# Order of k-pairs, and the choice of seven-product pairs, in the gate projection of the per-layer embedding

A Trainium2 kernel in Tile, reviewed for correctness before it was run.

## The reference

~~~python
import math, functools
import jax, jax.numpy as jnp
from jax import lax
import numpy as np
D_MODEL = 4096
BATCH = 1
SEQ = 256
DEPTH = 1
CHUNK = 64
LEFT_CHUNKS = 8
BAND = LEFT_CHUNKS + 1
ATT_WIDTH = D_MODEL // 2
CONV_WIDTH = D_MODEL - ATT_WIDTH
N_HEADS = 16
HEAD_DIM = ATT_WIDTH // N_HEADS
MAX_REL = 256
CONV_K = 31
PLE_DIM = 256
EPS = 1e-6
NEG_INF = -1e30
IN_COLS = 4 * ATT_WIDTH + 3 * CONV_WIDTH
kernel_name = "hymba_chunked_attn_conformer_conv_block"
def rms_norm(x, g):
    xf = x.astype(jnp.float32)
    y = xf * lax.rsqrt(jnp.mean(xf * xf, axis=-1, keepdims=True) + EPS)
    return (y * g.astype(jnp.float32)).astype(x.dtype)
def layer_norm(x, g, b):
    xf = x.astype(jnp.float32)
    mu = jnp.mean(xf, axis=-1, keepdims=True)
    xc = xf - mu
    var = jnp.mean(xc * xc, axis=-1, keepdims=True)
    y = xc * lax.rsqrt(var + EPS) * g.astype(jnp.float32) + b.astype(jnp.float32)
    return y.astype(x.dtype)
def rel_bias(table):
    i = np.arange(CHUNK)[:, None, None]
    j = np.arange(BAND)[None, :, None]
    k = np.arange(CHUNK)[None, None, :]
    dist = (LEFT_CHUNKS - j) * CHUNK + i - k
    idx = np.clip(dist, -MAX_REL, MAX_REL) + MAX_REL
    return table[:, idx].astype(jnp.float32)
def chunked_attention(q, k, v, table):
    B, T, H, Dh = q.shape
    NC = T // CHUNK
    qc = (q * (Dh ** -0.5)).reshape(B, NC, CHUNK, H, Dh)
    pad = ((0, 0), (LEFT_CHUNKS * CHUNK, 0), (0, 0), (0, 0))
    kc = jnp.pad(k, pad).reshape(B, NC + LEFT_CHUNKS, CHUNK, H, Dh)
    vc = jnp.pad(v, pad).reshape(B, NC + LEFT_CHUNKS, CHUNK, H, Dh)
    s = jnp.stack(
        [jnp.einsum('bcqhd,bckhd->bhcqk', qc, kc[:, j:j + NC],
                    preferred_element_type=jnp.float32) for j in range(BAND)],
        axis=4)
    s = s + rel_bias(table)[None, :, None]
    valid = (np.arange(NC)[:, None] - LEFT_CHUNKS + np.arange(BAND)[None, :]) >= 0
    s = jnp.where(valid[None, None, :, None, :, None], s, NEG_INF)
    pr = jax.nn.softmax(s.reshape(B, H, NC, CHUNK, BAND * CHUNK), axis=-1)
    pr = pr.reshape(B, H, NC, CHUNK, BAND, CHUNK).astype(v.dtype)
    o = functools.reduce(
        lambda acc, t: acc + t,
        [jnp.einsum('bhcqk,bckhd->bcqhd', pr[:, :, :, :, j], vc[:, j:j + NC]) for j in range(BAND)])
    return o.reshape(B, T, H * Dh)
def conv_module(a, g, w_dw, b_dw, ln_g, ln_b, w_pw, b_pw):
    u = a * jax.nn.sigmoid(g)
    u = jnp.pad(u, ((0, 0), (CONV_K - 1, 0), (0, 0)))
    u = lax.conv_general_dilated(
        u, w_dw[:, None, :], window_strides=(1,), padding='VALID',
        dimension_numbers=('NWC', 'WIO', 'NWC'),
        feature_group_count=CONV_WIDTH) + b_dw
    u = jax.nn.silu(layer_norm(u, ln_g, ln_b))
    return u @ w_pw + b_pw
def setup_inputs(seed: int = 0) -> dict:
    key = jax.random.key(seed)
    ks = jax.random.split(key, 20)
    n = jax.random.normal
    f = jnp.float32
    return {
        "x": n(ks[0], (BATCH, SEQ, D_MODEL), f),
        "p": n(ks[1], (DEPTH, BATCH, SEQ, PLE_DIM), f),
        "norm_in_g": 1.0 + 0.05 * n(ks[2], (DEPTH, D_MODEL), f),
        "w_in": n(ks[3], (DEPTH, D_MODEL, IN_COLS), f) * D_MODEL ** -0.5,
        "rel_table": 0.1 * n(ks[4], (DEPTH, N_HEADS, 2 * MAX_REL + 1), f),
        "w_dw": n(ks[5], (DEPTH, CONV_K, CONV_WIDTH), f) * CONV_K ** -0.5,
        "b_dw": 0.02 * n(ks[6], (DEPTH, CONV_WIDTH), f),
        "conv_ln_g": 1.0 + 0.05 * n(ks[7], (DEPTH, CONV_WIDTH), f),
        "conv_ln_b": 0.02 * n(ks[8], (DEPTH, CONV_WIDTH), f),
        "w_pw": n(ks[9], (DEPTH, CONV_WIDTH, CONV_WIDTH), f) * CONV_WIDTH ** -0.5,
        "b_pw": 0.02 * n(ks[10], (DEPTH, CONV_WIDTH), f),
        "attn_out_g": 1.0 + 0.05 * n(ks[11], (DEPTH, ATT_WIDTH), f),
        "conv_out_g": 1.0 + 0.05 * n(ks[12], (DEPTH, CONV_WIDTH), f),
        "w_out": n(ks[13], (DEPTH, D_MODEL, D_MODEL), f) * D_MODEL ** -0.5,
        "ple_norm_g": 1.0 + 0.05 * n(ks[14], (DEPTH, D_MODEL), f),
        "w_ple_gate": n(ks[15], (DEPTH, D_MODEL, D_MODEL), f) * D_MODEL ** -0.5,
        "b_ple_gate": 0.02 * n(ks[16], (DEPTH, D_MODEL), f),
        "w_ple": n(ks[17], (DEPTH, PLE_DIM, D_MODEL), f) * PLE_DIM ** -0.5,
        "final_g": 1.0 + 0.05 * n(ks[18], (D_MODEL,), f),
    }
def reference(x, p, norm_in_g, w_in, rel_table, w_dw, b_dw, conv_ln_g, conv_ln_b,
              w_pw, b_pw, attn_out_g, conv_out_g, w_out, ple_norm_g, w_ple_gate,
              b_ple_gate, w_ple, final_g):
    B, T, _ = x.shape
    h = x
    for i in range(DEPTH):
        xn = rms_norm(h, norm_in_g[i])
        proj = xn @ w_in[i]
        q, k, v, z_a, a_c, g_c, z_c = jnp.split(
            proj, np.cumsum([ATT_WIDTH] * 4 + [CONV_WIDTH] * 2)[:6].tolist(), axis=-1)
        shp = (B, T, N_HEADS, HEAD_DIM)
        y_a = chunked_attention(q.reshape(shp), k.reshape(shp), v.reshape(shp), rel_table[i])
        y_a = rms_norm(y_a, attn_out_g[i]) * jax.nn.silu(z_a)
        y_c = conv_module(a_c, g_c, w_dw[i], b_dw[i], conv_ln_g[i], conv_ln_b[i], w_pw[i], b_pw[i])
        y_c = rms_norm(y_c, conv_out_g[i]) * jax.nn.silu(z_c)
        h = h + jnp.concatenate([y_a, y_c], axis=-1) @ w_out[i]
        gate = jax.nn.sigmoid(rms_norm(h, ple_norm_g[i]) @ w_ple_gate[i] + b_ple_gate[i])
        h = h + gate * (p[i] @ w_ple[i])
    return rms_norm(h, final_g)
_drawn_inputs = setup_inputs
def setup_inputs(seed=0):
    import zlib
    import numpy as np
    out = dict(_drawn_inputs(seed))
    spreads = {}
    factors = {'b_dw': 3.814,
     'conv_ln_g': 2.827,
     'conv_ln_b': 8.0,
     'b_pw': 5.087,
     'attn_out_g': 3.434,
     'conv_out_g': 3.451,
     'ple_norm_g': 27.21,
     'b_ple_gate': 64.0}
    for name, (base, spread) in spreads.items():
        noise = np.random.default_rng([zlib.crc32(name.encode()), seed]).standard_normal(out[name].shape)
        drawn = base * np.exp(spread * noise) if base else spread * noise
        out[name] = __import__('jax').numpy.asarray(drawn.astype(out[name].dtype))
    for name, factor in factors.items():
        out[name] = (out[name] * factor).astype(out[name].dtype)
    return out
~~~

## The kernel before

This version passed the check below.

Parts that the change does not touch are left out, as marked.

~~~python
from collections import deque
from contextlib import ExitStack, contextmanager
from functools import partial
import concourse.bass as bass
import concourse.tile as tile
from concourse import mybir
from concourse.masks import make_identity
from concourse._compat import with_exitstack
F32 = mybir.dt.float32
F32R = mybir.dt.float32r
AF = mybir.ActivationFunctionType
ALU = mybir.AluOpType
AX = mybir.AxisListType
P = 128
NB = 512
KC = 2
WARM = (5, 3, 2)
EPS = 1e-6
NEG = -1e30
@with_exitstack
def hybrid_block(
    ctx: ExitStack,
# ... lines 23 to 43 left out
):
    nc = tc.nc
    _, T, D = x.shape
    NH = T // P
    AW = attn_out_g.shape[1]
    CW = conv_out_g.shape[1]
    H = rel_table.shape[1]
    HD = AW // H
    TAPS = w_dw.shape[1]
    PAD = TAPS - 1
    PLE = p.shape[3]
    KD = D // P
    KCW = CW // P
    GH = NB // HD
    MAXR = (rel_table.shape[2] - 1) // 2
    assert HD == P and NH == 2
    sides = [tc.nc.default_side, bass.opposite_side(tc.nc.default_side)]
    def pool(name, bufs, stack=ctx, side=0, **kw):
        return stack.enter_context(tc.tile_pool(name=name, bufs=bufs, side=sides[side], **kw))
# ... lines 63 to 73 left out
    def tmp_psum():
        return ps_tmp.tile([P, 512], F32, tag="tmp", name="tmp_ps")
    pin = tc.keep_in_program_order
    gin_rows = spool.tile([KD, P], F32, tag="s", name="gin_rows")
# ... lines 78 to 81 left out
    x_first = act.tile([P, NH, NB], F32, tag="act", name="xin")
# ... lines 83 to 88 left out
    w_first = [wpool.tile([P, 2, NB], F32, tag="w", name="wt") for _ in range(2)]
# ... lines 90 to 96 left out
    idle = spool.tile([P, NB], mybir.dt.bfloat16, tag="pT", name="idle")
    nc.vector.memset(idle, 0.0)
    idle_out = cpool.tile([P, 1], F32, name="idle_out")
# ... lines 100 to 105 left out
    ident = cpool.tile([P, P], F32, name="ident")
    make_identity(nc, ident)
    mean_w = spool.tile([P, P], F32, name="mean_w", bufs=1)
    nc.gpsimd.memset(mean_w, 1.0 / CW)
    mhalf = cpool.tile([P, NH], F32, name="mhalf")
# ... lines 111 to 117 left out
    g_in = cpool.tile([P, KD], F32, name="g_in")
    pin(nc.vector.tensor_copy(g_in, gin_ps[:, :KD]))
    def big_tile(pool=None):
        return (pool or big).tile([P, 4, 2, T], F32R, tag="big", name="big_t")
# ... lines 122 to 147 left out
    def weight_parts(w, col, k0, kc, tiles=None):
        wt = wpool.tile([P, KC, NB], F32, tag="w", name="wt")
# ... lines 150 to 154 left out
    def part_tiles():
        return [wpool.tile([P, KC, NB], F32R, tag=tag, name=tag, bufs=3) for tag in ("wh", "wl")]
# ... lines 157 to 168 left out
    def high_and_minus(wt):
        wh = wpool.tile([P, KC, NB], F32R, tag="wh", name="wh", bufs=3)
        nc.scalar.copy(wh, wt)
        low = spool.tile([P, KC, NB], F32R, tag="stage", name="low")
# ... lines 173 to 193 left out
    def product(w, col, lhs, kblocks, pool=None, tag="acc", fills=2):
        acc = [
            (pool or ps_acc).tile([P, NB], F32, tag=tag, name=f"acc{h}") for h in range(NH)
# ... lines 197 to 205 left out
    def sum_rows():
        return [spool.tile([P, NB], F32, tag="row", name="comb", bufs=3) for _ in range(2)]
# ... lines 208 to 242 left out
    def comb_tile(combs, n_kept=0):
        if len(combs) < D // NB // 2 - 1 + n_kept:
            combs.append(big_tile(more))
        else:
            combs.append(keep.tile([P, 4, 2, T], F32R, tag="comb", name="comb_t"))
# ... lines 248 to 259 left out
    def pair_parts(src):
        tiles = [upool.tile([P, 2, NB], F32R, tag=tag, name=tag) for tag in ("uh", "ul")]
        return parts_of(src, 2, tiles)[0]
    def units(text):
# ... lines 264 to 266 left out
        ]
    dense = units("1 0* 3 2* 5 4* 6* 7 8* 9 10* 11 12* 14* 13 15")
    denser = units("1 0* 3 2* 5 4* 13* 7- 6*- 8* 10*- 9 12* 14* 11 15")
    first = units("0 1 3 5 7 9 11 13 15 2* 8 4* 10 6* 12 14")
    early = units("1 3 5 0+ 7 9 2+ 11 13 4+ 15 8 6+ 10 12 14")
# ... lines 272 to 279 left out
    final = units("1 0* 3 2* 5 4* 6* 7 8* 9 10* 12* 11 13 14 15")
    late = units("1 3 5 7 9 11 13 15 0* 2 4* 6 8* 10* 12 14")
    def spare_places(tiles):
        return [[t[:, 0, q, P:] for q in range(2)] for t in tiles]
# ... lines 284 to 292 left out
    ):
        c = [[ps_acc.tile([P, NB], F32, tag="acc", name=f"acc{h}{j}") for j in range(2)] for h in range(NH)]
# ... lines 295 to 341 left out
        def sums_ahead(n):
            for m in range(n, min(n + 3, len(order))):
                if order[m][1] != "+" or m in sums:
                    continue
                ua = sums[m] = upool.tile([P, 2, NB], F32, tag="u", name="ua")
# ... lines 347 to 361 left out
        for n, (pair, seven, by_dma) in enumerate(order):
# ... lines 363 to 367 left out
            for k in range(2):
                wt = wpool.tile([P, 2, NB], F32, tag="w", name="wt")
# ... lines 370 to 396 left out
            if begins:
                for name in ("P1", "P5", "P7", "P6"):
                    helper[name] = ps_tmp.tile([P, NB], F32, tag="tmp", name=f"acc_{name}")
# ... lines 400 to 406 left out
            else:
                ua = ub = upool.tile([P, 2, NB], F32, tag="u", name="ua")
# ... lines 409 to 419 left out
            if seven == "*" and not sums:
                ub = upool.tile([P, 2, NB], F32, tag="u", name="ub")
# ... lines 422 to 444 left out
            if begins:
                tc.add_manual_dep(
# ... lines 447 to 457 left out
    QUARTERS = ((0, 0), (1, 0), (0, 1), (1, 1))
# ... lines 459 to 464 left out
    def sum_tiles(*homes):
        homes = homes or (dict(tag="stage"),) * 2
        t = [spool.tile([P, NH, NB], F32, name="z", **kw) for kw in homes]
# ... lines 468 to 484 left out
    def square_sum(dst, src, scale=1.0):
        junk = spool.tile([P, NB], mybir.dt.bfloat16, tag="junk", name="junk", bufs=1)
        to = junk.rearrange("q (g d) -> q g d", d=src.shape[2]) if len(src.shape) == 3 else junk[:, : src.shape[1]]
        return nc.scalar.activation(to, src, AF.Square, scale=scale, accum_out=dst)
    def rstd_of(partial, n, name):
        r = cpool.tile([P, partial.shape[1]], F32, name=name)
# ... lines 491 to 493 left out
    ssq_x = cpool.tile([P, NH, D // NB], F32, name="ssq_x")
    xT = []
    xS = {}
    for c in range(0, 4, 2):
        if c:
            t = upool.tile([P, 4, 2, T], F32R, tag="big", name="big_t", bufs=1)
        else:
            t = keep.tile([P, 4, 2, T], F32R, tag="comb", name="comb_t")
        xS.update({2 * c: (t, 0), 2 * c + 2: (t, 2)})
    r_x = cpool.tile([P, NH], F32, name="r_x")
    def combinations(c, then=lambda ins: None):
        rest = []
        def begin():
            rows = spool.tile([P, 2, NB], F32, tag="stage", name="comb")
# ... lines 508 to 511 left out
    def first_pairs(add):
        xin, weights, made = [x_first], [w_first], {}
        n_x = D // NB
        def load(n):
            weights.append([])
            for k in range(2):
                t = wpool.tile([P, 2, NB], F32, tag="w", name="wt")
                pin(nc.sync.dma_start(t, two_columns(w_in0, 2 * first[n][0] + k, o_a, o_g - o_a)))
                weights[n].append(t)
            if n < n_x:
                t = act.tile([P, NH, NB], F32, tag="act", name="xin")
# ... lines 523 to 593 left out
    prm_rows = spool.tile([n_rows, P], F32, tag="s", name="prm_rows")
    DWC = 4
    DWR = TAPS * KCW // DWC
    dw_rows = spool.tile([DWR, DWC, P], F32, tag="hd", name="dw_rows", bufs=5)
# ... lines 598 to 605 left out
    prm = cpool.tile([P, n_rows], F32, name="prm")
    ln_g, ln_b, bdw, ga, gc, gp = (prm[:, a : a + n] for a, (_, n) in zip(at, rows))
    dw = spool.tile([P, KCW, TAPS], F32, name="dw", bufs=1)
# ... lines 609 to 637 left out
    def comb_place(where, tag, **kw):
        return where.tile([P, 2, 2, T], F32R, tag=tag, name="comb_x", **kw), 0
# ... lines 640 to 644 left out
    def glu_conv(c):
# ... lines 646 to 658 left out
        uT = spool.tile([P, 4, T], F32, tag="hd", name="uT", bufs=5)
# ... lines 660 to 672 left out
        cv = act.tile([P, 4, T], F32, tag="act", name="cv")
# ... lines 674 to 678 left out
    def layer_norm_swish():
# ... lines 680 to 685 left out
        def stat(key, m, scale=1.0):
            st[key] = cpool.tile([P, T], F32, tag="ln_stat", name=key)
# ... lines 688 to 708 left out
        def variance(s):
# ... lines 710 to 716 left out
            st["r"] = cpool.tile([P, NH], F32, name="r_ln")
# ... lines 718 to 756 left out
    ssq_a = cpool.tile([P, NH, AW // NB], F32, name="ssq_a")
# ... lines 758 to 772 left out
    def attention(g):
        qT, kT, v, bias = qs[g], ks.pop(g), vs.pop(g), biases.pop(g)
        y = qT.rearrange("q g (h d) -> q h g d", h=NH)
        for hd in range(GH):
# ... lines 777 to 779 left out
            s = spool.tile([P, P + T], F32, tag="s", name="s")
            nm = spool.tile([P, NH], F32, tag="nm", name="nm")
            den = spool.tile([P, NH], F32, tag="den", name="den")
# ... lines 783 to 797 left out
            pT = spool.tile([P, 3 * P], F32, tag="pT", name="pT")
# ... lines 799 to 812 left out
    def hd_tile(name):
        return spool.tile([P, GH, T], F32, tag="hd", name=name, bufs=5)
# ... lines 815 to 827 left out
    def queries_of(g, st):
        qs[g] = act.tile([P, GH, T], F32, tag="act", name="qT")
# ... lines 830 to 844 left out
    def open_late():
        nonlocal more
        first_sums.close()
        more = pool("more", 4)
    n_g = H // GH
    assert n_g == CW // NB == 4
    glu_conv(0)
    glu_conv(1)
    load_bias(0)
    heads((o_q, 0), (o_k, 0))
    heads((o_v, 0), (o_v, 1))
    attention(0)
    glu_conv(2)
    load_bias(1)
    heads((o_q, 1), (o_k, 1))
    attention(1)
    glu_conv(3)
    moved = comb_place(spool, "hd", bufs=5)
    nc.scalar.copy(moved[0], xS[10][0])
    xS[10] = moved
    load_bias(2)
    heads((o_q, 2), (o_k, 2))
    heads((o_q, 3), (o_v, 2), order=early_six, fills=six_fills)
    attention(2)
    layer_norm_swish()
    load_bias(3)
    heads((o_k, 3), (o_v, 3), order=norm, fills=norm_fills, after_sevens=open_late)
    attention(3)
    r_a = rstd_of(ssq_a, AW, "r_a")
    def broadcast_row(src, n0, n, **kw):
        kw = kw or dict(tag="row", bufs=3)
        t = spool.tile([P, n], F32, name="row", **kw)
        nc.sync.dma_start(
            t, bass.AP(tensor=src.tensor, offset=src.offset + n0, ap=[[0, P], [1, n]])
        )
        return t
    fill(len(later))
    point = units("1 3 4 5 0* 6 2* 7"), units("0 1 2 3 4 5 6 7")
    uC = {}
    for c in range(2):
        uC[2 * c] = act.tile([P, 2, 2, T], F32R, tag="act", name="comb_u"), 0
        scratch = spool.tile([P, 2, NB], F32, tag="stage", name="comb")
        combine_again(*uC[2 * c], uS[c], 0, (scratch[:, 0], scratch[:, 1]))()
    first_scratch.close()
    spool = upool = pool("lpool", 2, side=1)
    y_c = []
    ssq_c = cpool.tile([P, NH, CW // NB], F32, name="ssq_c")
    for c0, order in zip(range(0, CW // NB, 2), point):
        row = broadcast_row(b_pw, c0 * NB, 2 * NB, tag="stage")
        rows = [row[:, j * NB : (j + 1) * NB] for j in range(2)]
        ys, z = [], []
        def y_tiles():
            ys.extend(act.tile([P, NH, NB], F32, tag="act", name="y_c") for _ in range(2))
        def on_helpers(helper):
            y_tiles()
            z.extend([ys[j][:, h, :] for j in range(2)] for h in range(NH))
            tt(z[0][0], helper["P1"], rows[0], ALU.add)
            helper_sums(helper, z)
            for h, j in QUARTERS[1:]:
                tt(z[h][j], z[h][j], rows[j], ALU.subtract if j else ALU.add)
        acc = mixed_product(w_pw[0], c0 * NB, uS, uC, order, on_helpers)
        if not z:
            y_tiles()
        for h, j in QUARTERS:
            y = ys[j][:, h, :]
            if z:
                tt(y, acc[h][j], y, ALU.subtract if j else ALU.add)
            else:
                tt(y, acc[h][j], rows[j], ALU.add)
            square_sum(ssq_c[:, h, c0 + j : c0 + j + 1], y)
        y_c.extend(ys)
    nc.scalar.activation(idle_out, ssq_c[:, 0, 1:2], AF.Silu)
    r_c = rstd_of(ssq_c, CW, "r_c")
    xS = [xS[0][0]]
    for c in range(2, D // NB):
        if c % 2 == 0:
            comb_tile(xS, 1)
        combine_again(xS[c // 2], 2 * (c % 2), xT[c], 0, sum_rows())()
    combine_into_places(13, xT)
    def gated(ys, c0, col, r_y, order, ahead):
        z = []
        def on_helpers(helper):
            z.extend(sum_tiles()[1])
            nc.scalar.copy(z[0][0], helper["P1"])
            helper_sums(helper, z)
        acc = mixed_product(w_in0, col + c0 * NB, xT, xS, order, on_helpers, ahead=ahead, fills=(2,))
        for h, j in QUARTERS:
            zz, y = z[h][j], ys[c0 + j][:, h]
            tt(zz, acc[h][j], zz, ALU.subtract if j else ALU.add)
            nc.scalar.activation(zz, zz, AF.Silu, scale=r_x[:, h : h + 1])
            if len(y.shape) == 3:
                zz = zz.rearrange("q (g d) -> q g d", d=HD)
            later.append(partial(stt, y, y, r_y[:, h : h + 1], zz, ALU.mult, ALU.mult))
    def before_last(make):
        return lambda pair: make(0) if pair == dense[-1][0] else None
    yT, yS = [], []
    def y_ahead(pair):
        while len(yT) < min(pair // 2 + 2, D // NB):
            c = len(yT)
            if c == D // NB - 2:
                fill(len(later))
            y, g, at = (y_a[c], ga, 4 * c) if c < len(y_a) else (y_c[c - len(y_a)], gc, 4 * (c - len(y_a)))
            operand(
                y, g[:, at : at + 4], c, yT, yS, None if c else more, combined=c < D // NB - 1
            )
        if pair == late[9][0]:
            rest = []
            later.append(
                lambda: rest.append(combine_again(yS[-1], 2, yT[-1], 0, sum_rows()))
            )
            later.append(lambda: rest.pop()())
    for ys, o_z, r_y in ((y_a, o_za, r_a), (y_c, o_zc, r_c)):
        for c0 in range(0, len(ys), 2):
            last = ys is y_c and c0 + 2 == len(ys)
            gated(
                ys, c0, o_z, r_y, denser,
                before_last(y_ahead) if last else None,
            )
    hs, hT, hS = [], [], []
    pT = []
    def embedding():
        pin = spool.tile([P, NH, PLE], F32, tag="row", name="pin", bufs=3)
        nc.sync.dma_start(pin, p[0, 0].rearrange("(h q) n -> q h n", q=P))
        pT.append(big_tile(more))
        for b, pt in enumerate(transposed(pin, range(PLE // P))):
            split_from_psum(pT[0], b, pt, 1.0)
    def h_ahead(pair):
        while len(hT) < min(pair // 2 + 2, D // NB):
            c = len(hT)
            operand(hs[c], gp[:, 4 * c : 4 * c + 4], c, hT, hS)
            if len(hT) == D // NB:
                embedding()
    ssq_h = cpool.tile([P, NH, D // NB], F32, name="ssq_h")
    for c0 in range(0, D // NB, 2):
        for j in range(2):
            hc = act.tile([P, NH, NB], F32, tag="act", name="hc")
            c = c0 + j
            nc.sync.dma_start(
                hc, x[0, :, c * NB : (c + 1) * NB].rearrange("(h q) n -> q h n", q=P)
            )
            hs.append(hc)
        def on_helpers(helper):
            _, z = sum_tiles()
            h00, h01, h10, h11 = (hs[c0 + j][:, h, :] for h in range(NH) for j in range(2))
            tt(h00, helper["P1"], h00, ALU.add)
            helper_sums(helper, z)
            tt(h01, h01, z[0][1], ALU.subtract)
            tt(h10, h10, z[1][0], ALU.add)
            tt(h11, h11, z[1][1], ALU.subtract)
        acc = mixed_product(
            w_out[0], c0 * NB, yT, yS, denser if c0 else late, on_helpers,
            ahead=y_ahead if c0 == 0 else before_last(h_ahead) if c0 + 2 == D // NB else None,
            fills=(2,),
        )
        for h, j in QUARTERS:
            hc = hs[c0 + j][:, h, :]
            tt(hc, acc[h][j], hc, ALU.add)
            later.append(partial(square_sum, ssq_h[:, h, c0 + j : c0 + j + 1], hc))
        if c0 == 0:
            combine_into_places(13, yT)
    fill(len(later))
    r_h = rstd_of(ssq_h, D, "r_h")
    n_f = D // NB
    ssq_f = cpool.tile([P, NH, n_f + 2], F32, name="ssq_f")
    nc.vector.memset(ssq_f[:, :, :1], EPS)
    square_f = partial(square_sum, scale=D ** -0.5)
    def gated_pair(c0, order, ahead):
        z, rows, fgs = [], [], []
        def on_begin():
            rows.extend(broadcast_row(b_ple_gate, (c0 + j) * NB, NB) for j in range(2))
        def on_helpers(helper):
            z.extend(sum_tiles()[1])
            stt(z[0][0], helper["P1"], r_h[:, :1], rows[0], ALU.mult, ALU.add)
            helper_sums(helper, z)
            for h, j in QUARTERS[1:]:
                zz = z[h][j]
                stt(
                    zz, zz, r_h[:, h : h + 1], rows[j],
                    ALU.mult, ALU.subtract if j else ALU.add,
                )
            fgs.extend(broadcast_row(final_g, (c0 + j) * NB, NB) for j in range(2))
        acc = mixed_product(
            w_ple_gate[0], c0 * NB, hT, hS, order, on_helpers, ahead=ahead, fills=(4,),
            on_begin=on_begin,
        )
        pacc = [
            product(w_ple[0], (c0 + j) * NB, pT, PLE // P, pool=ps_tmp, tag="tmp", fills=0)
            for j in range(2)
        ]
        squares, weights = [], []
        for h, j in QUARTERS:
            gt, hc = z[h][j], hs[c0 + j][:, h, :]
            stt(gt, acc[h][j], r_h[:, h : h + 1], gt, ALU.mult, ALU.subtract if j else ALU.add)
            nc.scalar.activation(gt, gt, AF.Sigmoid)
            later.append(partial(tt, gt, pacc[j][h], gt, ALU.mult))
            later.append(partial(nc.gpsimd.dma_start, hc, gt, accum_op=ALU.add))
            squares.append(partial(square_f, ssq_f[:, h, 1 + c0 + j : 2 + c0 + j], hc))
            weights.append(partial(tt, hc, hc, fgs[j], ALU.mult))
        later.extend(squares + weights)
    for c0 in range(0, n_f - 2, 2):
        gated_pair(c0, dense if c0 else late, None if c0 else h_ahead)
    c0 = n_f - 2
    _, z = sum_tiles()
    def kept():
        t = big_tile(more).rearrange("q a b t -> q (a b t)")
        return [
            t[:, i * 2 * NB : (i + 1) * 2 * NB].rearrange("q (j n) -> q j n", n=NB)
            for i in range(2)
        ]
    rows, fgs = [], []
    def on_begin():
        rows.extend(broadcast_row(b_ple_gate, (c0 + j) * NB, NB) for j in range(2))
    def scaled(h, j):
        zz = z[h][j]
        return stt(zz, zz, r_h[:, h : h + 1], rows[j], ALU.mult, ALU.subtract if j else ALU.add)
    def on_helpers(helper):
        stt(z[0][0], helper["P1"], r_h[:, :1], rows[0], ALU.mult, ALU.add)
        helper_sums(helper, z)
        fgs.extend(broadcast_row(final_g, (c0 + j) * NB, NB) for j in range(2))
    acc, add_left = mixed_product(
        w_ple_gate[0], c0 * NB, hT, hS, final, on_helpers, fills=(4,), on_begin=on_begin,
        left=[None] * 3 + [kept] * 3,
    )
    fill(len(later))
    w_p = []
    for j in range(2):
        wt = wpool.tile([P, 2, NB], F32, tag="w", name="wt")
        nc.sync.dma_start(
            wt, w_ple[0, :, (c0 + j) * NB : (c0 + j + 1) * NB].rearrange("(k q) n -> q k n", q=P)
        )
        w_p.append(pair_parts(wt))
    def embedded(h, j):
        pacc = ps_tmp.tile([P, NB], F32, tag="tmp", name="pacc")
        for k in range(PLE // P):
            accumulate(pacc, h, pT, k, *w_p[j], k, PLE // P, then=pin)
        return pacc
    def gate(h, j, a, op, cols=slice(0, NB)):
        gt = z[h][j][:, cols]
        pin(stt(gt, a, r_h[:, h : h + 1], gt, ALU.mult, op))
        pin(nc.scalar.activation(gt, gt, AF.Sigmoid))
    def add_gated(h, j, pacc, at, cols=slice(0, NB)):
        gt, hc = z[h][j][:, cols], hs[c0 + j][:, h, cols]
        pin(tt(gt, pacc[:, cols], gt, ALU.mult))
        pin(tt(hc, hc, gt, ALU.add))
        return partial(square_f, ssq_f[:, h, at : at + 1], hc)
    def weigh(h, j):
        pin(tt(z[h][j], hs[c0 + j][:, h, :], fgs[j], ALU.mult))
    end = cpool.tile([P, 2, NH], F32, name="end")
    def sum_of(h, at):
        s = end[:, 0, h : h + 1]
        pin(nc.vector.tensor_reduce(s, ssq_f[:, h, :at], AX.X, ALU.add))
        return s
    def rstd_with(h, s, at):
        r = end[:, 1, h : h + 1]
        pin(tt(r, ssq_f[:, h, at : at + 1], s, ALU.add))
        nc.gpsimd.tensor_tensor(r, r, mhalf[:, :1], ALU.pow)
        return r
    def store(h, r, blocks=range(n_f)):
        for c in blocks:
            t = hs[c][:, h, :] if c < c0 else z[h][c - c0]
            if c % 2:
                pin(nc.scalar.activation(t, t, AF.Identity, scale=r))
            else:
                pin(nc.vector.tensor_scalar(t, t, r, None, ALU.mult))
            nc.sync.dma_start(out[0, h * P : (h + 1) * P, c * NB : (c + 1) * NB], t)
    pin(scaled(0, 1))
    add_left(0, range(2))
    gate(0, 0, acc[0][0], ALU.add)
    gate(0, 1, acc[0][1], ALU.subtract)
    pin(scaled(1, 0))
    for j in range(2):
        pin(add_gated(0, j, embedded(0, j), n_f - 1 + j)())
    weigh(0, 0)
    r = rstd_with(0, sum_of(0, n_f), n_f)
    weigh(0, 1)
    add_left(1, [0])
    gate(1, 0, acc[1][0], ALU.add)
    store(0, r, range(n_f // 2))
    paccs = [embedded(1, j) for j in range(2)]
    pin(add_gated(1, 0, paccs[0], n_f - 1)())
    pin(scaled(1, 1))
    pin(stt(z[1][1], acc[1][1], r_h[:, 1:2], z[1][1], ALU.mult, ALU.subtract))
    halves = [slice(i * NB // 2, (i + 1) * NB // 2) for i in range(2)]
    squares = []
    for i, cols in enumerate(halves):
        part = ps_acc.tile([P, NB], F32, tag="acc", name="part")
        add_left(1, [1], part, cols)
        gate(1, 1, part[:, cols], ALU.add, cols)
        if i == 0:
            store(0, r, range(n_f // 2, n_f))
        squares.append(add_gated(1, 1, paccs[1], n_f + i, cols))
        if i == 0:
            pin(squares[0]())
    s = sum_of(1, n_f + 1)
    pin(squares[1]())
    weigh(1, 0)
    r = rstd_with(1, s, n_f + 1)
    weigh(1, 1)
    store(1, r)
_INS = ['x', 'p', 'norm_in_g', 'w_in', 'rel_table', 'w_dw', 'b_dw', 'conv_ln_g', 'conv_ln_b',
        'w_pw', 'b_pw', 'attn_out_g', 'conv_out_g', 'w_out', 'ple_norm_g', 'w_ple_gate',
        'b_ple_gate', 'w_ple', 'final_g']
_OUTS = [((1, 256, 4096), 'float32')]
def kernel(**inputs):
    import numpy as _np
    import concourse.bacc as _bacc
    import concourse.tile as _tile
    from concourse import mybir as _mybir
    from concourse.bass_utils import run_bass_kernel_spmd as _run
    nc = _bacc.Bacc("TRN2", target_bir_lowering=False, num_devices=1, dynamic_dma_scratch_size=1024)
    arrays, args = {}, []
    for name in _INS:
        a = _np.ascontiguousarray(inputs[name])
        arrays[f"in_{name}_dram"] = a
        args.append(nc.dram_tensor(f"in_{name}_dram", a.shape, _mybir.dt.from_np(a.dtype), kind="ExternalInput").ap())
    for i, (shape, dtype) in enumerate(_OUTS):
        dt = _mybir.dt.from_np(_np.dtype(dtype))
        args.append(nc.dram_tensor(f"out_{i}_dram", shape, dt, kind="ExternalOutput").ap())
    with _tile.TileContext(nc) as tc:
        hybrid_block(tc, *args)
    r = _run(nc, [arrays], core_ids=[0])
    got = tuple(r.results[0][f"out_{i}_dram"] for i in range(len(_OUTS)))
    return got[0]
~~~

## The change

The gate projection `w_ple_gate` runs over four pairs of column blocks. The middle two used the order `dense`, in which eight of the sixteen k-pairs are computed with seven products instead of eight. The change gives them `denser`, already used by the `z` and `w_out` projections, which adds pair 13 to the seven-product pairs and moves some preparation work to DMA. The aim is less TensorE time in the gate stage with the same result.

~~~diff
--- before.py
+++ after.py
@@ -1041,9 +1041,9 @@
             squares.append(partial(square_f, ssq_f[:, h, 1 + c0 + j : 2 + c0 + j], hc))
             weights.append(partial(tt, hc, hc, fgs[j], ALU.mult))
         later.extend(squares + weights)
     for c0 in range(0, n_f - 2, 2):
-        gated_pair(c0, dense if c0 else late, None if c0 else h_ahead)
+        gated_pair(c0, denser if c0 else late, None if c0 else h_ahead)
     c0 = n_f - 2
     _, z = sum_tiles()
     def kept():
         t = big_tile(more).rearrange("q a b t -> q (a b t)")
~~~

## The check

The check is the build for the chip, then a run in the instruction-level simulator with its race detector on. The run must end, and the outputs must be finite and agree with the reference within bounds. The ways it can end:

A. it passes
B. a data race: two accesses to the same memory (SBUF, PSUM or DRAM) that nothing orders, a PSUM bank conflict among them
C. a semaphore race: a wait that different increments can meet, or an increment or clear that is not ordered with a wait and can change what the wait sees
D. deadlock or hang: instructions wait on each other for ever, whether the build finds the cycle, the simulator stops, or the run times out
E. NaN or inf turns up in an output or on the way
F. wrong values: finite, but they differ from the reference by more than the check allows
G. a read of memory that was never written or still holds another tile's data, or an access out of bounds
H. the build refuses the kernel: no space, an operand or instruction that the hardware rules do not allow, or a check of the builder such as low-precision accumulation
I. the chip stops the program with an error

## The review, before the run

**Which trips change.** `n_f = D // NB = 8`, so `range(0, n_f - 2, 2)` gives c0 = 0, 2, 4. Trip 0 keeps `late` and the last pair keeps `final`. Trips 2 and 4, output columns 1024 to 3071, now run `denser`.

**The two orders.** Both list all sixteen pairs once. `dense` stars 0, 2, 4, 6, 8, 10, 12, 14. `denser` stars those eight and also `13*`, and marks `7-`, `6*-` and `10*-`. The new demands are the left-hand combinations of pair 13 and some DMA-assisted preparation.

**Where left-hand combinations come from.** A starred pair needs sums of its activation blocks.
- For even pairs they sit in the S tiles. `combine_again(xS[c // 2], 2 * (c % 2), xT[c], 0, sum_rows())` makes one set per block c, from the first two k-blocks, which is pair 2c.
- `hS` is built the same way by `operand(hs[c], gp[...], c, hT, hS)`. Eight blocks give eight sets, exactly the stars of `dense`. Pair 13 is the second pair of block 6 and has no set there.
- The ninth set is made elsewhere, by `combine_into_places(13, ...)`. `spare_places` returns `t[:, 0, q, P:]`, the second row half of k-block 0 in both parts of an operand tile. A starred even pair appears not to need that quarter once its sums exist.

**Who writes pair 13's set.** This is the place that deserves the least trust.
- For x, `combine_into_places(13, xT)` stands before the `gated` loop that uses `denser`.
- For y, `if c0 == 0: combine_into_places(13, yT)` stands after the trip with `late` and before the trips with `denser`.
- For h there is no such call. `gated_pair`, `h_ahead`, `embedding` and the loop over c0 are all visible, and none has it.
- A hidden automatic step in `operand` or `mixed_product` is unlikely, because the x and y calls would then be redundant.

**What the matmuls read.** `mixed_product` receives `hT` and `hS`, so its places for pair 13 are most likely quarters of the `hT` tiles. Those still hold ordinary h data from other k-blocks. By the end of trip 0 `h_ahead` has filled all eight tiles, so the bytes are written, live and finite. The read is legal and ordered after its writers, but the contents are wrong. A registry still pointing at `yT` would give a stale read instead, but `spare_places(tiles)` takes its tiles as an argument.

**Size of the error.** Pair 13 is 256 of 4096 contraction rows. `ple_norm_g` is scaled by 27.21 and the weights have standard deviation 1/64, so the gate pre-activation spreads by about 27. Pair 13's share is about 27/4, or 6.8. Wrong combinations give errors of that size or more. Roughly a fifth of pre-activations lie within 7 of zero, so many sigmoids move by tenths up to one. They multiply `p @ w_ple`, of unit size, over half the columns. No tolerance meant for float32r split products covers that.

**Checked and found safe.**
- PSUM: four `acc` tiles and four helpers `P1`, `P5`, `P7`, `P6`, as under `dense`. `pacc` reuses `ps_tmp` afterwards, unchanged.
- Slots: `denser` already ran with `lpool` as `spool` and `upool` in the `z` and `w_out` stages. The `row` tag (bufs=3) has the same visible users, `rows` then `fgs`.
- Helper timing: the first star is the second unit and the last star the fourteenth in both orders.
- `final` leaves 13 unstarred and reads plain `hT`, which nothing has overwritten. It stays correct.
- `before_last` uses `dense[-1][0]`, still 15.
- Semaphores are generated by the framework, and the change adds no manual dependency.
- NaN: all operands are finite and sigmoid is bounded.
- Build: shapes and dtypes match the earlier uses of `denser`.

Chances: A 4%, B 1%, C 0.5%, D 2.5%, E 0.5%, F 85%, G 4%, H 2%, I 0.5%.

Forecast: F.

## The result

The version deadlocked.

~~~text
DeadlockException: Deadlock detected!
Tile big_t_15009 (needed by I-15015, InstActivation from kernel.py::125) is waiting for a slot of tag 'big' of pool 'big' (bufs=8); all of that tag's slots are held by big_t_11655, big_t_11774, big_t_11841, big_t_14664, big_t_14693, big_t_14815, big_t_14880, big_t_14944.
Tile wh_15198 (needed by I-15200, InstTensorCopy from kernel.py::162) is waiting for a slot of tag 'wh' (without tag= or offset=, a tile's tag is its name) of pool 'wpool' (bufs=3); all of that tag's slots are held by wh_15106, wh_15122, wh_15182.
Tile tmp_ps_15139 (needed by I-15140, InstMatmult from kernel.py::136) is waiting for a slot of tag 'tmp' of pool 'ps_tmp' (bufs=4); all of that tag's slots are held by tmp_ps_15010, tmp_ps_15028, tmp_ps_15075, tmp_ps_15093.
Tile wt_15305 (needed by I-15306, InstDMACopy from kernel.py::373) is waiting for a slot of tag 'w' of pool 'wpool' (bufs=5); all of that tag's slots are held by wt_15180, wt_15214, wt_15216, wt_15250, wt_15252.
If the tiles on a line above must be live at the same time, raise bufs= for their tag or give some of them another tag.
  line 1163, in kernel: with _tile.TileContext(nc) as tc:
~~~

## The repair

A later version passed the same check. Against the failing version:

~~~diff
--- before.py
+++ after.py
@@ -1037,18 +1037,20 @@
             stt(gt, acc[h][j], r_h[:, h : h + 1], gt, ALU.mult, ALU.subtract if j else ALU.add)
             nc.scalar.activation(gt, gt, AF.Sigmoid)
             later.append(partial(tt, gt, pacc[j][h], gt, ALU.mult))
             later.append(partial(nc.gpsimd.dma_start, hc, gt, accum_op=ALU.add))
             squares.append(partial(square_f, ssq_f[:, h, 1 + c0 + j : 2 + c0 + j], hc))
             weights.append(partial(tt, hc, hc, fgs[j], ALU.mult))
         later.extend(squares + weights)
     for c0 in range(0, n_f - 2, 2):
         gated_pair(c0, denser if c0 else late, None if c0 else h_ahead)
+        if c0 == 0:
+            combine_into_places(13, hT)
     c0 = n_f - 2
     _, z = sum_tiles()
     def kept():
         t = big_tile(more).rearrange("q a b t -> q (a b t)")
         return [
             t[:, i * 2 * NB : (i + 1) * 2 * NB].rearrange("q (j n) -> q j n", n=NB)
             for i in range(2)
         ]
     rows, fgs = [], []
~~~

## Why

**The fault.** The change gives trips c0 = 2 and c0 = 4 of `gated_pair` the order `denser`, which contains `13*`. A seven-product pair needs combined left-hand blocks. For pair 13 they come from `combine_into_places(13, ...)`, which is called for `xT` and `yT` but not for `hT`. The call's result is not used and `mixed_product` receives only `hT, hS` as left operands. The places must therefore be kept in state outside the call, and during the gate stage that state still names the y places. The bodies are left out, so this is an inference, but the tool's message supports it.

**Who holds the slots.** The message lists three old holders and five newer ones in the 8-slot tag `big`.
- `y_ahead` and `h_ahead` share one schedule. Blocks 0 and 1 are made at pair 15 of the preceding projection. In `late`, block 2 follows at pair 3, block 3 at pair 5, block 4 at pair 7 and block 5 at pair 9.
- The five newer tiles are numbered 14664, 14693, 14815, 14880 and 14944, and the waiter is 15009. The gaps are 29, 122, 65, 64 and 65. This fits `hT[0]` to `hT[4]`, with `hT[5]` waiting.
- The old tiles are 11655, 11774 and 11841. Subtracting them from 14693, 14815 and 14880 gives 3038, 3041 and 3039. An almost constant shift marks them as `yT[1]`, `yT[2]` and `yT[3]`.
- A set of combinations is `[P, 2, 2, T]`, or 1024 columns. One tile's spare places are two runs of 128, or 256 columns, so a set needs four tiles. `yT[0]` lies in `more` (`None if c else more`), which leaves three in `big`.

**The cycle.** In code order, the first write of `hT[5]` stands in trip c0 = 0, inside `h_ahead`. The last readers of the three y tiles stand later, in the pair-13 products of trips c0 = 2 and 4. The waiter therefore comes before the accesses that would release its slot.

Those later products write `acc` and `tmp` tiles, whose slots trip c0 = 0 still holds while it waits for `hT[5]`, so they cannot run first. Eight h tiles need all eight slots, and three are pinned: 3 + 5 = 8.

The other lines of the message are most likely backlog.
- By the same spacing, `hT[6]` and `hT[7]` would start near 15074 and 15138.
- The four `tmp` holders (15010, 15028, 15075, 15093) then look like transposes of blocks 5 and 6 that cannot be copied out. `tmp_ps_15139` would be the first transpose of block 7.
- The `wh` and `w` tiles fit weights queued behind stalled products.

Under `dense` no gate unit computed pair 13 with seven products, so the last use of the y places was in the `w_out` trips and all eight slots came free.

**The repair.** Both added lines belong to the cure: `if c0 == 0:` and `combine_into_places(13, hT)`. They point pair 13 at h places before the first `denser` trip, so nothing in the gate stage reads `yT` and its slots are released.

The position matters. `late` has pairs 2 and 6 unstarred and presumably still reads the quarters that would be overwritten. `denser` and `final` star 0, 2, 4 and 6. The switch to `denser` stays as it was.

This cures the cause and does not only silence the check. Raising `bufs=` for `big` alone, as the message suggests, would by the same reading not be enough: `yT[0]`, three tiles of `hS` and `pT` need five slots of `more`, which has four. With slots and space enough in both pools it should build, but pair 13 would then multiply combinations of y with the gate weights (not run).

**Not settled.** The body of `combine_into_places`, the form of the state it keeps, and the exact four tiles it takes are not shown.

## On a chip

The deadlock is found while the kernel is built, so no program reaches a chip. By the code, a build with enough slots in `big` and `more` would carry the same missing call to the chip and give wrong gate values without an error (not run).

## The review in hindsight

The review found the cause: pair 13 has no set for h, because the call made for x and y is missing. It chose F at 85% and gave D 2.5%.

The step that went wrong is: "A registry still pointing at `yT` would give a stale read instead, but `spare_places(tiles)` takes its tiles as an argument." The argument of a helper says nothing about where the result is kept. Both visible calls of `combine_into_places(13, ...)` use no return value, and `mixed_product(w_ple_gate[0], c0 * NB, hT, hS, ...)` passes no places. A record that outlives the call was therefore the likelier reading.

The second slip is "stale read". A tile is released only after all its accessors, so a late reader keeps the tile alive and its slot occupied. The question was then which tiles must fit beside it. `operand(hs[c], gp[...], c, hT, hS)` names no pool, and neither does the y call for c above 0. Both sets therefore draw on the default `big`, which the line "Slots" did not examine.

The number of slots in `big` is among the lines left out, so the exact count could not be made there. `more = pool("more", 4)` is shown, and in it a live `yT[0]`, three tiles of `hS` and `pT` would make five. The competition between old y tiles and new h tiles could be seen.

## What to carry to other kernels

When a stage gets a schedule that another stage already uses, list the preparation calls that stage made and check that each is repeated for the new operand. A result kept in outer state does not go missing when its renewal is forgotten: it still names the earlier operand, and reading it extends that operand's life. Count the slots with those tiles still live, from their new last reader back to the first write that needs the space.
